# A change to a kernel

A Trainium2 kernel in Tile. Each change is traced through the code before it is run; then its result is given, and at the end why.

## The inputs

From the reference program:

~~~python
D_MODEL = 1024
BATCH = 1
SEQ = 256
DEPTH = 2
GRID_W = 64
CTX_LEN = 256
N_MIXERS = 3
D_FF = 2816
N_MOD = 9
ALPHA = (2 * DEPTH) ** 0.25
BETA = (8 * DEPTH) ** -0.25
LN_EPS = 1e-5
ML_INNER = 2 * D_MODEL
ML_HEADS = 4
ML_HEAD_DIM = ML_INNER // ML_HEADS
ML_QKV_BLOCK = 4
ML_CHUNK = 64
ML_CONV = 3
AT_HEADS = 16
AT_KV_HEADS = 4
AT_HEAD_DIM = 64
AT_WINDOW = 128
AT_BLOCK = 128
AT_SIDE_BLOCKS = -(-AT_WINDOW // AT_BLOCK)
ROPE_BASE = 10000.0
SC_WIDTH = 3
N_A = (DEPTH + 2) // N_MIXERS
N_B = (DEPTH + 1) // N_MIXERS
N_C = DEPTH // N_MIXERS
kernel_name = 'hybrid_mlstm_swa_shortconv_flow_backbone'
_drawn_inputs = setup_inputs
def setup_inputs(seed: int = 0) -> dict:
    key = jax.random.key(seed)
    ks = jax.random.split(key, 26)
    f32 = jnp.float32
    nrm = lambda k, shape, s: jax.random.normal(k, shape, f32) * s
    D, E, H, F = D_MODEL, ML_INNER, ML_HEADS, D_FF
    at_cols = (AT_HEADS + 2 * AT_KV_HEADS) * AT_HEAD_DIM
    ml_b_if = jnp.concatenate([nrm(ks[15], (N_A, 2, H), 0.1),
                               jnp.linspace(3.0, 6.0, H, dtype=f32) + nrm(ks[16], (N_A, 2, H), 0.1)], axis=-1)
    return {
        'x': nrm(ks[0], (BATCH, SEQ, D), 1.0),
        'c': nrm(ks[1], (BATCH, D), 1.0),
        'ctx': nrm(ks[2], (BATCH, CTX_LEN, D), 1.0),
        'c_ctx': nrm(ks[3], (D,), 1.0),
        'mod_w': nrm(ks[4], (DEPTH, D, N_MOD * D), 0.5 * D ** -0.5),
        'mod_b': nrm(ks[5], (DEPTH, N_MOD * D), 0.02),
        'ln_g': 1.0 + nrm(ks[6], (DEPTH, 3, D), 0.02),
        'ln_b': nrm(ks[7], (DEPTH, 3, D), 0.02),
        'ffn_w_in': nrm(ks[8], (DEPTH, 2, D, 2 * F), D ** -0.5),
        'ffn_w_out': nrm(ks[9], (DEPTH, 2, F, D), BETA * F ** -0.5),
        'ml_w_up': nrm(ks[10], (N_A, D, 2 * E), D ** -0.5),
        'ml_conv_w': nrm(ks[11], (N_A, ML_CONV, E), ML_CONV ** -0.5),
        'ml_conv_b': nrm(ks[12], (N_A, E), 0.02),
        'ml_w_qkv': nrm(ks[13], (N_A, 3, E // ML_QKV_BLOCK, ML_QKV_BLOCK, ML_QKV_BLOCK), ML_QKV_BLOCK ** -0.5),
        'ml_w_if': nrm(ks[14], (N_A, 2, 3 * E, 2 * H), 0.1 * (3 * E) ** -0.5),
        'ml_b_if': ml_b_if,
        'ml_skip': 1.0 + nrm(ks[17], (N_A, E), 0.02),
        'ml_norm_g': 1.0 + nrm(ks[18], (N_A, E), 0.02),
        'ml_w_down': nrm(ks[19], (N_A, E, D), BETA * E ** -0.5),
        'at_w_qkv': nrm(ks[20], (N_B, D, at_cols), D ** -0.5),
        'at_sink': nrm(ks[21], (N_B, AT_HEADS), 0.5),
        'at_w_o': nrm(ks[22], (N_B, AT_HEADS * AT_HEAD_DIM, D), BETA * (AT_HEADS * AT_HEAD_DIM) ** -0.5),
        'sc_w_in': nrm(ks[23], (N_C, D, 3 * D), D ** -0.5),
        'sc_conv_w': nrm(ks[24], (N_C, SC_WIDTH, D), SC_WIDTH ** -0.5),
        'sc_w_out': nrm(ks[25], (N_C, D, D), BETA * D ** -0.5),
    }
def setup_inputs(seed=0):
    import zlib
    import numpy as np
    out = dict(_drawn_inputs(seed))
    spreads = {}
    factors = {'mod_b': 3.791,
     'ml_conv_b': 7.44,
     'ml_w_if': 8.0,
     'ml_skip': 54.704,
     'ml_norm_g': 35.645,
     'at_sink': 64.0}
    for name, (base, spread) in spreads.items():
        noise = np.random.default_rng([zlib.crc32(name.encode()), seed]).standard_normal(out[name].shape)
        drawn = base * np.exp(spread * noise) if base else spread * noise
        out[name] = __import__('jax').numpy.asarray(drawn.astype(out[name].dtype))
    for name, factor in factors.items():
        out[name] = (out[name] * factor).astype(out[name].dtype)
    return out
~~~

## The kernel

This version passes the check below. Parts that the changes do not touch are left out, as marked.

~~~python
from contextlib import ExitStack
import numpy as np
import concourse.bass as bass
import concourse.tile as tile
from concourse import mybir
F32 = mybir.dt.float32
F32R = mybir.dt.float32r
BF16 = mybir.dt.bfloat16
I32 = mybir.dt.int32
U32 = mybir.dt.uint32
AF = mybir.ActivationFunctionType
ALU = mybir.AluOpType
AX = mybir.AxisListType
PSUM = bass.MemoryType.PSUM
D = 1024
F = 2816
KD = D // 128
ALPHA = 2.0 ** 0.5
EPS = 1e-5
C0, C1, ALL = slice(0, 256), slice(256, 512), slice(0, 512)
# ... lines 21 to 27 stand in the diff
class Norm:
    def __init__(s, k, gb, AB, halves):
        nc = k.nc
        s.k, s.gb, s.AB, s.halves = k, gb, AB, halves
        cols = slice(halves[0].start, halves[-1].stop)
        s.u = None if AB is None else k.new_u()
        s.ready = {cs.start: Ev() for cs in halves}
        s.a1, s.a2, s.sq = k.a(name="acc1"), k.a(name="acc2"), {}
        cp, sh = k.ps("shift"), k.a(name="shift")
        k.mm(cp[:, cols], k.ones[128], k.as_[0][:, cols], True, True)
        nc.scalar.activation(sh[:, cols], cp[:, cols], AF.Copy)
        for d in range(KD):
            nc.gpsimd.tensor_tensor(out=k.as_[d][:, cols], in0=k.as_[d][:, cols], in1=sh[:, cols], op=ALU.subtract)
        if AB is not None:
            s.ag = k.sp.tile([128, 2, 8], F32, tag="ag", name="ag", bufs=2)
            for t in range(2):
                nc.vector.tensor_scalar(out=s.ag[:, t], in0=gb[t], scalar1=ALPHA, scalar2=None, op0=ALU.mult)
    def add(s, d, cols):
        k, nc = s.k, s.k.nc
        r = k.as_[d][:, cols]
        if d == 0:
            nc.scalar.activation(s.a2[:, cols], r, AF.Square)
            return
        if d not in s.sq:
            s.sq = {d: k.a(name="sq")} if d < 6 else {**s.sq, d: k.a(name="sq")}
        sq = s.sq[d]
        nc.scalar.activation(sq[:, cols], r, AF.Square)
        eng = nc.vector if d >= 6 else nc.gpsimd
        eng.tensor_tensor(out=s.a1[:, cols], in0=(k.as_[0][:, cols] if d == 1 else s.a1[:, cols]), in1=r, op=ALU.add)
        eng.tensor_tensor(out=s.a2[:, cols], in0=s.a2[:, cols], in1=sq[:, cols], op=ALU.add)
    def finish(s, cs):
        k, nc = s.k, s.k.nc
        P = nc.gpsimd
        yield LAT[0] if cs == s.halves[0] else LAT[1]
        st = k.ps("stat")
        o = 256 - cs.start
        k.mm(st[:, cs], k.ones[1024], s.a1[:, cs], True, True)
        for n, a in enumerate((s.a1, s.a2)):
            for t in range(2):
                k.mm(st[:, o + 2 * n + t:o + 2 * n + t + 1], a[:, cs.start + 128 * t:cs.start + 128 * t + 128], k.ones1, False, True)
                k.T += 50
        mu = s.a1
        w = [k.sp.tile([128, 2], F32, tag=f"ln{n}", name="ln", bufs=2) for n in range(4)]
        with k.tc.high_priority(offset=400):
            nc.scalar.activation(w[0], st[:, o:o + 2], AF.Square)
            nc.scalar.activation(w[1], st[:, o + 2:o + 4], AF.Copy, bias=EPS)
            P.tensor_tensor(out=w[1], in0=w[1], in1=w[0], op=ALU.subtract)
            y = k.rsqrt(w[1], w[2], w[3])
        nc.scalar.activation(mu[:, cs], st[:, cs], AF.Copy)
        for d in range(KD):
            r = k.as_[d][:, cs]
            P.tensor_tensor(out=r, in0=r, in1=mu[:, cs], op=ALU.subtract)
        yield LAT[2]
        bc = k.ps("rstd")
        for t in range(2):
            k.mm(bc[:, cs.start + 128 * t:cs.start + 128 * t + 128], y[:, t:t + 1].to_broadcast([128, 128]), k.ident, t == 0, True)
        c = 0 if cs == C1 else 1
        s.ready[cs.start].t = k.T + (LAT[3] if cs == s.halves[0] else LAT[4])
        y = bc[:, cs]
        for d in range(KD):
            r = k.as_[d][:, cs]
            nc.vector.tensor_tensor(out=r, in0=r, in1=y, op=ALU.mult)
            if s.u is not None:
                A, B = s.AB
                k.modulate(r, A[:, d, c:c + 1], B[:, d, c:c + 1], cs, s.u[d], d % 2 == DV)
        if s.u is not None:
            for d in range(KD):
                r = k.as_[d][:, cs]
                nc.gpsimd.tensor_scalar(out=r, in0=r, scalar1=s.ag[:, 0, d:d + 1], scalar2=s.ag[:, 1, d:d + 1], op0=ALU.mult, op1=ALU.add)
class Kern:
    def __init__(k, tc, ins, out, es):
# ... lines 99 to 107 left out
        k.dp = pool("scr", 1, space=bass.MemoryType.DRAM)
        k.T = 0.0
# ... lines 110 to 115 left out
    def a(k, dt=F32, name="a"):
        return k.ap.tile([128, 512], dt, tag="a", name=name)
# ... lines 118 to 121 left out
    def spawn(k, gen, prio):
        k.tasks.append([prio, len(k.tasks), gen, k.T])
        k.tasks.sort(key=lambda t: t[:2])
    def drive(k):
        def due(x):
            if isinstance(x, Ev):
                return float("inf") if x.t is None else x.t
            if isinstance(x, (list, tuple)):
                return max(map(due, x))
            return x
        while any(t[0] < 100 for t in k.tasks):
            k.pump()
            now = [t for t in k.tasks if due(t[3]) <= k.T]
            fill = [t for t in now if t[0] >= 100]
            t = fill[0] if fill and (k.tokens > 0 or len(fill) == len(now)) else (now[0] if now else None)
            if t is None:
                k.T = min(due(t[3]) for t in k.tasks)
                assert k.T < float("inf"), "every task waits"
                continue
            try:
                x = next(t[2])
                t[3] = x if isinstance(x, (Ev, list, tuple)) else k.T + x
            except StopIteration:
                k.tasks.remove(t)
    def mm(k, out, lhsT, rhs, start, stop, tp=None, share=1):
        kw = {} if tp is None else {"tile_position": tp}
# ... lines 148 to 151 left out
        k.T += max(n * (4 if rhs.dtype == F32 else 1) / 2.4, 60.0) / share
    def tr(k, out, in_, p=128):
        k.nc.tensor.transpose(out, in_, k.ident[0:p, 0:p])
        k.T += 109
# ... lines 156 to 159 left out
    def plan_raw(k, load, items):
        r = {"load": load, "tile": None, "left": len(items), "at": None}
        k.plan.append(("raw", r))
        for it in items:
            k.plan.append(("w", r) + it)
    def pump(k, key=None):
        while k.p_raw < len(k.plan) and (k.plan[k.p_raw][0] == "w" or k.raws_out < N_RAW):
            kind, r = k.plan[k.p_raw][:2]
            if kind == "raw":
                r["tile"] = k.rp.tile([128, 2048], F32, tag="r", name="raw")
                r["load"](r["tile"])
                k.dma_t = max(k.dma_t, k.T) + 3000
# ... lines 172 to 174 left out
        while k.p_w < k.p_raw:
            e = k.plan[k.p_w]
            if e[0] == "w":
                r, name, n, split = e[1:]
                if k.w_out + n > W_CAP:
                    break
                if r["at"] > k.T and key is None:
                    break
                k.w_out += n
                k.parts[name] = (split(r["tile"]), n, max(k.T, r["at"]) + 1500)
# ... lines 185 to 190 left out
    def need(k, key):
        while key not in k.parts:
            was = (k.p_raw, k.p_w)
            k.pump(key)
            assert was != (k.p_raw, k.p_w), ("weights out of order", key, k.w_out, k.raws_out)
        parts, n, t = k.parts[key]
        if t > k.T:
            yield t - k.T
        return parts
# ... lines 200 to 211 stand in the diff
            k.nc.sync.dma_start(r[:, 0:1024 * n].rearrange("p (a b) -> p a b", a=8), w[:, c0:c0 + 128 * n].rearrange("(a p) c -> p a c", p=128))
        def split(i):
            return lambda r: [k.split(r[:, 0:1024 * n].rearrange("p (a b) -> p a b", a=8)[:, 4 * h:4 * h + 4, i * 128:i * 128 + 128], 4) for h in range(2)]
        k.plan_raw(load, [(name + (i,), 4, split(i)) for i in range(n)])
    def plan_tokmaj(k, name, w, c0):
        def load(r):
            k.nc.sync.dma_start(r.rearrange("p (a b) -> p a b", a=8), w[:, c0:c0 + 256].rearrange("(a p) c -> p a c", p=128))
        k.plan_raw(load, [(name, 8, lambda r: [k.split(r.rearrange("p (a b) -> p a b", a=8)[:, 2 * a:2 * a + 2, :], 2) for a in range(4)])])
    def plan_up(k, l, j, ms):
        w = k.i["ffn_w_in"][l, j]
        ms = list(ms)
        while ms:
            n = 2 if len(ms) > 1 and ms[0] % 2 == 0 else 1
            mark = len(k.plan)
            for s in range(2):
                k.plan_cols(("up", l, j, s, ms[0]), w, s * F + ms[0] * 128, n)
                for i in range(n):
                    k.key_up[l, j, ms[0] + i, s] = ("up", l, j, s, ms[0], i)
            seg = k.plan[mark:]
            raws, its = [e for e in seg if e[0] == "raw"], [e for e in seg if e[0] == "w"]
# ... lines 232 to 238 stand in the diff
                kn = min(6 if n > 8 else 8, n - r0)
                def load(r, r0=r0, kn=kn, dp=dp):
# ... lines 241 to 247 stand in the diff
        nc = k.nc
        k.par = k.c_([128, k.i["par"].shape[1]], "par")
        nc.sync.dma_start(k.par[:, 0:256], k.i["par"][:, 0:256])
        k.ident = k.c_([128, 128], "ident")
        nc.gpsimd.dma_start(k.ident, k.i["ident"])
        nc.gpsimd.dma_start(k.par[:, 256:], k.i["par"][:, 256:])
# ... lines 254 to 259 left out
        cs = k.c_([128, 16], "cs")
        nc.scalar.activation(cs, P(240, 16), AF.Silu)
        k.cw = k.c_([128, 8, 34], "cw")
        nc.vector.memset(k.cw, 0.0)
        nc.vector.tensor_copy(k.cw[:, :, 2:4], cs.rearrange("p (c t) -> p t c", c=2))
# ... lines 265 to 284 left out
    def mods(k, l, items):
        nc = k.nc
        raws = []
        def load(n):
# ... lines 289 to 292 left out
            k.dma_t = max(k.dma_t, k.T) + 1500
            raws.append((raw.rearrange("p (a b) -> p a b", a=4), k.dma_t + 2500))
        n = 2 * len(items)
        for i in range(min(N_MRAW, n)):
            load(i)
        acc = None
        for i in range(n):
            rv, t = raws[i]
            yield max(0.0, t - k.T)
            if acc is None:
# ... lines 303 to 308 left out
            if i + N_MRAW < n:
                load(i + N_MRAW)
        ev = k.a(name="mev")
        with k.tc.high_priority(offset=400):
            nc.scalar.activation(ev[:, 0:256], acc[:, 0:256], AF.Copy)
        yield 2000
        k.mod_out(l, items, ev)
    def mod_out(k, l, items, ev):
# ... lines 317 to 321 left out
        with k.tc.high_priority(offset=400):
            nc.vector.tensor_reduce(out=red, in_=tp[:, 0:256].rearrange("p (b g r) -> p b r g", b=2, g=4)[:, :, 0:4, :], axis=AX.X, op=ALU.add)
        for q, (j, c) in enumerate(items):
            nc.vector.tensor_tensor(out=k.mod[l][:, j, 2 * c:2 * c + 2, :], in0=red[:, :, 2 * q:2 * q + 2],
                                    in1=k.modb[l][:, j, 2 * c:2 * c + 2].unsqueeze(2).to_broadcast([128, 2, 2]), op=ALU.add)
    def mod_stream(k, todo):
        for l, js in todo:
            it = [(j, c) for j in js for c in range(4)]
            for n in range(0, len(it), 2):
                k.tokens = max(0, k.tokens - 1)
                yield from k.mods(l, it[n:n + 2])
                for j, c in it[n:n + 2]:
                    if c == 3:
                        k.mod_ev[l, j].t = k.T + 600
    def mod_wait(k, l, js):
        yield [k.mod_ev[l, j] for j in js]
    def coef(k, l, s, gb, name):
# ... lines 339 to 342 left out
        for c in range(2):
            nc.vector.scalar_tensor_tensor(out=A[:, :, c], in0=sc[:, :, c], scalar=1.0, in1=g, op0=ALU.add, op1=ALU.mult)
            nc.vector.scalar_tensor_tensor(out=B[:, :, c], in0=sc[:, :, c], scalar=1.0, in1=b, op0=ALU.add, op1=ALU.mult)
        nc.vector.tensor_tensor(out=B, in0=B, in1=sh, op=ALU.add)
        return A, B
    def gates(k, l, s, wt):
# ... lines 349 to 358 stand in the diff
        f = k.a(name="uf")
        if dve:
            nc.vector.tensor_scalar(out=f[:, cs], in0=n, scalar1=A, scalar2=B, op0=ALU.mult, op1=ALU.add)
        else:
            nc.scalar.activation(f[:, cs], n, AF.Identity, bias=B, scale=A)
        nc.scalar.activation(u[0][:, cs], f[:, cs], AF.Copy)
        nc.vector.tensor_tensor(out=u[1][:, cs], in0=f[:, cs], in1=u[0][:, cs].bitcast(F32), op=ALU.subtract)
    def new_u(k):
        return [(k.a(F32R, f"uh{t}"), k.a(F32R, f"ul{t}")) for t in range(KD)]
    def start(k, n0):
# ... lines 369 to 372 left out
        def load(c):
            fc = slice(c * 256, c * 256 + 256)
# ... lines 375 to 391 left out
        def products(c):
# ... lines 393 to 399 left out
            nc.scalar.activation(ev[:, 0:256], acc[:, 0:256], AF.Copy)
            return ev
        def streams(c):
            tok = raws[c][1]
            out = []
            for e in range(2):
# ... lines 406 to 410 left out
                nc.gpsimd.tensor_scalar(out=k.as_[2 * c + e], in0=x, scalar1=ALPHA, scalar2=None, op0=ALU.mult)
                out.append(x)
            return out
        def inputs(c, ev, xs):
            k.mod_out(0, [(0, c), (1, c)], ev)
            nc.vector.tensor_scalar(out=A[:, 2 * c:2 * c + 2], in0=k.mod[0][:, 1, 2 * c:2 * c + 2], scalar1=1.0, scalar2=None, op0=ALU.add)
            for e in range(2):
                d = 2 * c + e
                for cs, cd in ((C0, 1), (C1, 0)):
                    k.modulate(xs[e][:, cs], A[:, d, cd:cd + 1], k.mod[0][:, 0, d, cd:cd + 1], cs, u[d], e == 1)
        load(0)
        k.as_ = [k.a(name="as") for _ in range(KD)]
        u = k.u = k.new_u()
        A = k.c_([128, 8, 2], "A0")
        gv = [[k.ps("gv") for _ in range(2)] for _ in range(n0)]
        load(1)
        ev, xs = products(0), streams(0)
        inputs(0, ev, xs)
        for c in range(4):
            rv = raws[c][2]
            hl = []
            for i in range(4):
                a, s = divmod(i, 2)
                hi, lo = k.w(), k.w()
                nc.scalar.activation(hi[:, 0:W], rv[:, s, a, :], AF.Copy)
                nc.vector.tensor_tensor(out=lo[:, 0:W], in0=rv[:, s, a, :], in1=hi[:, 0:W].bitcast(F32), op=ALU.subtract)
                hl.append((hi, lo))
            if c < 3:
                ev, xs = products(c + 1), streams(c + 1)
            for i in range(4):
                a, s = divmod(i, 2)
                t = 2 * c + a
                for m in range(n0):
                    ms = slice(m * 128, (m + 1) * 128)
                    k.mm3(gv[m][s], (hl[i][0][:, ms], hl[i][1][:, ms]), u[t], t == 0, t == KD - 1)
# ... lines 446 to 448 left out
            if c < 2:
                load(c + 2)
        k.h0 = [k.glu(gv[m], ALL) for m in range(n0)]
    def glu(k, gv, cols):
        nc = k.nc
        sg = k.a(name="sg")
        nc.scalar.activation(sg[:, cols], gv[0][:, cols], AF.Silu)
        nc.vector.tensor_tensor(out=sg[:, cols], in0=sg[:, cols], in1=gv[1][:, cols], op=ALU.mult)
        return k.hilo(sg[:, cols], "h", cols)
    def apply(k, p, pc, u, cols):
        for t in range(KD):
            wh, wl = pc[t // 4]
            k.mm3(p[:, cols], (wh[:, t % 4], wl[:, t % 4]), (u[t][0][:, cols], u[t][1][:, cols]), t == 0, t == KD - 1)
            yield 0
    def g_up(k, l, j, u, ms, cols, h, pace=()):
        for m in ms:
            gv = []
            for s in range(2):
# ... lines 467 to 469 left out
                yield from k.apply(p, pc, u, cols)
                k.done(key)
                gv.append(p)
            h.append(k.glu(gv, cols))
            if m in pace:
                k.tokens += 1
    def g_first(k, l, j, n, norm, halves, h):
        gv = [[k.ps("gv") for _ in range(2)] for _ in range(n)]
        yield from k.g_heads([p for g in gv for p in g], [k.key_up[l, j, m, s] for m in range(n) for s in range(2)], norm, halves)
        cols = slice(halves[0].start, halves[-1].stop)
        for g in gv:
            h.append(k.glu(g, cols))
    def g_heads(k, ps, keys, norm, halves, more=None):
        u = norm.u
        for n, cs in enumerate(halves):
            yield norm.ready[cs.start]
            pcs = []
            for key in keys:
                pcs.append((yield from k.need(key)))
            for t in range(KD):
                for p, pc in zip(ps, pcs):
                    wh, wl = pc[t // 4]
                    k.mm3(p[:, cs], (wh[:, t % 4], wl[:, t % 4]), (u[t][0][:, cs], u[t][1][:, cs]), t == 0, t == KD - 1)
                    yield 0
# ... lines 494 to 507 stand in the diff
                    hh = h[t]
# ... lines 509 to 531 stand in the diff
        P.tensor_tensor(out=t, in0=y, in1=y, op=ALU.mult)
        P.tensor_tensor(out=t, in0=t, in1=v, op=ALU.mult)
        P.tensor_scalar(out=t, in0=t, scalar1=-0.5, scalar2=1.5, op0=ALU.mult, op1=ALU.add)
        P.tensor_tensor(out=y, in0=y, in1=t, op=ALU.mult)
        return y
    def g_ffn(k, l, j, u, s, halves, h0, mk_norm, pace0=(), pace1=()):
        cols = slice(halves[0].start, halves[-1].stop)
        h = list(h0)
        yield from k.g_up(l, j, u, range(len(h0), 12), cols, h, pace0)
        yield from k.mod_wait(l, [3 * s + 2])
        G = k.gates(l, s, 0.5)
        yield from k.g_down(("dn", l, j, 0), 12, h, G, halves)
        h = []
        yield from k.g_up(l, j, u, range(12, 22), cols, h, pace1)
        norm = yield from mk_norm()
        yield from k.g_down(("dn", l, j, 1), 10, h, G, halves, norm)
        return norm
    def plan_ffn_rest(k, l, j, n0):
        w = k.i["ffn_w_out"][l, j]
        k.plan_up(l, j, range(n0, 12))
        k.plan_down(("dn", l, j, 0), w[0:1536], 12)
        k.plan_up(l, j, range(12, 22))
        k.plan_down(("dn", l, j, 1), w[1536:2816], 10)
    def mk_norm(k, l, j, l2, s2, name, halves):
        def go():
            yield from k.mod_wait(l2, [3 * s2, 3 * s2 + 1])
            gb = (k.lng[l][j], k.lnb[l][j])
            return Norm(k, gb, k.coef(l2, s2, gb, name), halves)
        return go
    def plan_ml_setup(k):
        def load(s):
            return lambda r: k.nc.sync.dma_start(r[:, 0:1024], k.i["wif"][s])
        for s in range(3):
            k.plan_raw(load(s), [(("wif", s), 0, lambda r, s=s: k.ml_fold(r, s))])
    def ml_blocks(k):
# ... lines 567 to 571 left out
        V.tensor_tensor(out=tv, in0=bkr, in1=k.b3[0].unsqueeze(2).to_broadcast([128, 16, 4, 4]), op=ALU.mult)
        m = k.c_([128, 16, 4], "mqk")
        V.tensor_reduce(out=m, in_=tv, axis=AX.X, op=ALU.add)
        mh, ml = k.c_([128, 16, 4], "mqkh", F32R), k.c_([128, 16, 4], "mqkl", F32R)
        V.tensor_copy(mh, m)
        V.tensor_tensor(out=ml, in0=m, in1=mh.bitcast(F32), op=ALU.subtract)
# ... lines 578 to 582 left out
        for x, m in enumerate((k.trib, k.trif)):
            V.tensor_scalar(out=k.order[:, x, :], in0=m, scalar1=BIG, scalar2=-BIG, op0=ALU.mult, op1=ALU.add)
    def ml_fold(k, r, s):
# ... lines 586 to 588 left out
        V.tensor_tensor(out=pr, in0=rv, in1=k.b3[s].unsqueeze(3).to_broadcast([128, 16, 4, 16]), op=ALU.mult)
        q = k.a(name="gw")
        if s != 1:
            V.memset(q, 0.0)
            k.gw.append(q.rearrange("p (j g) -> p j g", g=32))
        o = q.rearrange("p (j g) -> p j g", g=32)[:, :, 0:16]
        V.tensor_reduce(out=o, in_=pr.rearrange("p j d g -> p j g d"), axis=AX.X, op=ALU.add)
        if s == 1:
            V.tensor_tensor(out=k.gw[0][:, :, 0:16], in0=k.gw[0][:, :, 0:16], in1=o, op=ALU.add)
    def blockdiag(k, compact, j0, dt, name):
        o = k.a(dt, name)
        src = compact[:, j0:j0 + 4, :]
        if src.dtype == F32R:
            src = src.bitcast(F32)
        k.nc.vector.tensor_tensor(out=o.rearrange("p (j n c) -> p j n c", j=4, c=4),
                                  in0=src.unsqueeze(2).to_broadcast([128, 4, 32, 4]),
                                  in1=k.mask4.unsqueeze(1).unsqueeze(3).to_broadcast([128, 4, 32, 4]), op=ALU.mult)
        return o
    def plan_ml(k):
        w = k.i["ml_w_up"]
        k.plan_cols(("xm", 0), w, 0, 2)
        k.plan_cols(("xm", 2), w, 256, 1)
        k.plan_cols(("xm", 3), w, 384, 1)
        for j in range(4, 16, 2):
# ... lines 613 to 620 stand in the diff
        for t in range(KD):
            w = (pc[t // 2][0][:, t % 2], pc[t // 2][1][:, t % 2])
            uh, ul = u[t][0][:, tok], u[t][1][:, tok]
            k.mm(o, uh, w[0], t == 0 and first, False)
            k.mm(o, uh, w[1], False, False)
            k.mm(o, ul, w[0], False, t == KD - 1)
            yield 0
    def g_ml_main(k, norm, G, mk_norm):
        u = norm.u
        yield norm.ready[0]
        xm = [k.ps("xm") for _ in range(3)]
        yield from k.g_heads(xm, [k.key_xm(j) for j in range(3)], norm, (C0, C1))
        for j in range(3):
            k.spawn(k.g_tile(j, xm[j]), 5)
        for d in range(KD):
            k.nc.gpsimd.dma_start(k.rs[d], k.as_[d])
        k.as_ = None
        del xm
        for j in range(3, 16):
# ... lines 640 to 642 left out
                yield k.tile_ev[j - 3]
            p = k.ps("xm")
            yield from k.apply(p, pc, u, ALL)
            k.done(key)
            k.spawn(k.g_tile(j, p), 5)
            del p
            if j in (7, 11):
                k.tokens += 1
        k.spawn(k.g_side_a(), 4)
        k.spawn(k.g_side_b(), 5)
        for q in range(8):
            pc = yield from k.need(("z", q))
            for tp in range(2):
                p = k.ps("z")
                for th in range(2):
                    tok = slice((2 * tp + th) * 128, (2 * tp + th + 1) * 128)
                    yield from k.tok_major(p[:, th * 256:(th + 1) * 256], u, tok, pc, th == 0)
                zt = k.a(name="zt")
                k.nc.scalar.activation(zt, p, AF.Tanh, scale=0.5)
# ... lines 662 to 675 stand in the diff
        h, jj = divmod(j, 4)
        if jj == 0:
            k.bd[h] = [k.blockdiag(x, 4 * h, F32R, "bm") for x in k.mq] + [k.blockdiag(k.b3[2], 4 * h, F32, "bv")]
        es = slice(jj * 128, (jj + 1) * 128)
        xm = k.a(name="xm")
        V.tensor_copy(xm, p)
        xc = k.a(name="xc")
        nc.scalar.activation(xc, p, AF.Copy, scale=k.convw[1][:, j:j + 1])
        del p
        x2, c2 = xm.rearrange("p (s t) -> p s t", s=2), xc.rearrange("p (s t) -> p s t", s=2)
        V.scalar_tensor_tensor(out=c2[:, :, 1:256], in0=x2[:, :, 0:255], scalar=k.convw[0][:, j:j + 1], in1=c2[:, :, 1:256], op0=ALU.mult, op1=ALU.add)
        V.scalar_tensor_tensor(out=c2[:, :, 0:255], in0=x2[:, :, 1:256], scalar=k.convw[2][:, j:j + 1], in1=c2[:, :, 0:255], op0=ALU.mult, op1=ALU.add)
        nc.scalar.activation(xc, xc, AF.Silu, bias=k.convb[:, j:j + 1])
        xcp = k.hilo(xc, "xc")
        sx = k.a(name="sx")
        nc.scalar.activation(sx, xc, AF.Copy, scale=k.skip[:, j:j + 1])
# ... lines 692 to 694 left out
        for t in range(4):
            k.mm(pv[:, t * 128:(t + 1) * 128], xm[:, t * 128:(t + 1) * 128], k.bd[h][2][:, es], t == 0, True)
        vt = k.a(name="vt")
        nc.scalar.activation(vt, pv, AF.Copy)
# ... lines 699 to 702 left out
        k.mm3(pq, (k.bd[h][0][:, es], k.bd[h][1][:, es]), xcp, True, True)
        qp = k.hilo(pq, "q")
# ... lines 705 to 707 left out
        if j % 2 == 1:
            if j == 1:
                k.gacc = k.ps("gacc")
            for g, (wv, x) in enumerate(k.gin):
# ... lines 712 to 716 left out
        if jj == 0:
            k.sb = [k.ps("S") for _ in range(3)]
        for t in range(4):
            o = k.sb[0][:, t * 256:(t + 1) * 256] if t < 2 else k.sb[t - 1]
            keys = slice(0, 256 if t < 2 else 512)
            tok = slice(t * 128, (t + 1) * 128)
            for n, (a, b) in enumerate(((0, 0), (0, 1), (1, 0))):
                k.mm(o, qp[a][:, tok], xcp[b][:, keys], jj == 0 and n == 0 and t != 1, jj == 3 and n == 2)
        if jj == 3:
            S = []
            for x in k.sb:
                s = k.a(name="S")
                nc.scalar.activation(s, x, AF.Copy, scale=512.0 ** -0.5)
                S.append(s)
# ... lines 731 to 733 left out
        k.tile_ev[j].t = k.T
    def g_gates(k):
# ... lines 736 to 739 left out
        nc.scalar.activation(ev, k.gacc, AF.Copy)
# ... lines 741 to 745 left out
        G = sm([4, 2, 2, 4], "G")
# ... lines 747 to 764 left out
        def run(x, t, c, rhs, w=nl):
# ... lines 766 to 790 left out
        view = lambda p: p[:, 0:256].rearrange("p (t x h) -> p t x h", t=4, x=2)[:, :, :, 0:4]
        k.nM, k.em = sm([4, 2, 4], "nM"), sm([4, 2, 4], "em")
        V.tensor_scalar(out=k.nM, in0=view(pm), scalar1=-1.0, scalar2=None, op0=ALU.mult)
        V.tensor_tensor(out=k.em, in0=k.nM, in1=view(pa), op=ALU.add)
        V.tensor_tensor(out=k.em, in0=k.em, in1=G[:, :, :, 0, :], op=ALU.subtract)
        nc.scalar.activation(k.em, k.em, AF.Exp)
    def g_weights(k, h):
        nc, V = k.nc, k.nc.vector
        ab, ad = [], []
        for x in range(2):
# ... lines 801 to 804 left out
            nc.scalar.activation(t, p, AF.Copy)
            nc.gpsimd.tensor_tensor(out=d.rearrange("p (t s) -> p t s", t=4), in0=t.rearrange("p (t s) -> p t s", t=4),
                                    in1=k.order[:, x, :].unsqueeze(1).to_broadcast([128, 4, 128]), op=ALU.add)
            ab.append(t)
            ad.append(d)
# ... lines 810 to 814 left out
        cr = lambda a, b: slice(a * 128, b * 128)
        def chain(t):
# ... lines 817 to 821 left out
            for x in range(2):
# ... lines 823 to 827 left out
                for n, sp in enumerate(reach[x, t]):
                    V.scalar_tensor_tensor(out=w[:, cr(*sp)], in0=w[:, cr(*sp)], scalar=1.0, in1=S[:, cr(*sp)], op0=ALU.mult, op1=ALU.mult,
                                           accum_out=den[:, x, n:n + 1])
                W.append(w)
            rc = k.sp.tile([128, 2], F32, tag="rc", name="rc", bufs=4)
            V.tensor_tensor(out=rc, in0=den[:, :, 0], in1=den[:, :, 1], op=ALU.add)
            V.scalar_tensor_tensor(out=rc, in0=rc, scalar=-1.0, in1=rc, op0=ALU.mult, op1=ALU.max)
# ... lines 835 to 839 left out
            nc.scalar.activation(full[:, al], full[:, al], AF.Copy, scale=rc[:, n:n + 1])
            for sp in spans:
                V.scalar_tensor_tensor(out=full[:, cr(*sp)], in0=part[:, cr(*sp)], scalar=rc[:, 1 - n:2 - n], in1=full[:, cr(*sp)], op0=ALU.mult, op1=ALU.add)
# ... lines 843 to 848 left out
        pT = [k.ps("AT") for _ in range(3)]
        for t in range(4):
            for s in range(2 if t < 2 else 4):
                o = pT[s][:, t * 128:(t + 1) * 128] if s < 2 else pT[2][:, (s - 2) * 256 + (t - 2) * 128:(s - 2) * 256 + (t - 1) * 128]
                k.tr(o, A[t][:, s * 128:(s + 1) * 128])
            del A[t]
            if t < 2:
                A[t + 2] = chain(t + 2)
            else:
                ab = ad = None
            yield 3500
        k.AT[h].v = [k.hilo(p, "AT") for p in pT]
        k.AT[h].t = k.T + 2500
        k.S[h] = None
    def g_head(k, h):
        nc, V = k.nc, k.nc.vector
        E = slice(h * 512, (h + 1) * 512)
        v, hz = [], []
# ... lines 867 to 877 stand in the diff
            hz.append(z)
        yield 3000
        st = k.sp.tile([128, 4, 6], F32, tag="bst", name="bst", bufs=2)
        mv = k.sp.tile([128, 4, 2], F32, tag="bmv", name="bmv", bufs=2)
        for t in range(4):
            p = k.ps("h")
            ns = 2 if t < 2 else 4
            for s in range(ns):
                c = slice(t * 128, (t + 1) * 128) if s < 2 else slice((s - 2) * 256 + (t - 2) * 128, (s - 2) * 256 + (t - 1) * 128)
                i = s if s < 2 else 2
                k.mm3(p, (AT[i][0][:, c], AT[i][1][:, c]), v[s], s == 0, s == ns - 1)
                yield 0
            z = hz[t]
            V.scalar_tensor_tensor(out=z, in0=z, scalar=1.0, in1=p, op0=ALU.add, op1=ALU.mult)
            V.bn_stats(out=st[:, t], in_=z)
            V.bn_aggr(out=mv[:, t], in_=st[:, t])
        del p, AT, v
        k.AT[h].v = None
        ve = k.sp.tile([128, 4], F32, tag="ve", name="ve", bufs=2)
        V.tensor_scalar(out=ve, in0=mv[:, :, 1], scalar1=4 * EPS, scalar2=None, op0=ALU.add)
        rs = k.rsqrt(ve, *(k.sp.tile([128, 4], F32, tag="rsn", name="rsn", bufs=4) for _ in range(2)))
        for t in range(4):
            V.tensor_scalar(out=hz[t], in0=hz[t], scalar1=mv[:, t, 0:1], scalar2=rs[:, t:t + 1], op0=ALU.subtract, op1=ALU.mult)
        yield 6000
        for jj in range(4):
            j = 4 * h + jj
            x = k.a(name="xl")
            nc.sync.dma_start(x, k.xs[j])
            p = k.ps("hT")
            for t in range(4):
                k.tr(p[:, t * 128:(t + 1) * 128], hz[t][:, jj * 128:(jj + 1) * 128])
            V.scalar_tensor_tensor(out=x, in0=p, scalar=k.normg[:, j:j + 1], in1=x, op0=ALU.mult, op1=ALU.add)
            k.hn[j].v = k.hilo(x, "hn")
            k.hn[j].t = k.T + 3000
            yield 0
    def g_side_a(k):
        yield from k.g_gates()
        yield from k.g_weights(0)
# ... lines 916 to 931 stand in the diff
        k.gin, k.bd, k.S, k.gacc = [], {}, {}, None
# ... lines 933 to 939 stand in the diff
        k.plan_cols(("k",), w, 1024, 2)
        k.plan_tokmaj(("v",), w, 1280)
        for gp in range(2):
            for kh in range(2):
                def load(r, kh=kh, gp=gp):
                    k.nc.sync.dma_start(r.rearrange("p (a b) -> p a b", a=4),
                                        w[kh * 512:(kh + 1) * 512, gp * 512:(gp + 1) * 512].rearrange("(a p) c -> p a c", p=128))
                def split(a):
                    def go(r):
                        src = r[:, a * 512:(a + 1) * 512].rearrange("p (g r c) -> p r g c", g=2, r=4)
                        hi, lo = k.w(), k.w()
                        h4, l4 = (x.rearrange("p (r g c) -> p r g c", g=2, r=4) for x in (hi, lo))
                        k.nc.scalar.activation(h4, src, AF.Copy)
                        k.nc.vector.tensor_tensor(out=l4, in0=src, in1=h4.bitcast(F32), op=ALU.subtract)
                        return hi, lo
                    return go
                k.plan_raw(load, [(("q", gp, 4 * kh + a), 2, split(a)) for a in range(4)])
        k.plan_down(("wo",), k.i["at_w_o"], 8)
    def rope(k, f, n, ev):
        nc, V = k.nc, k.nc.vector
        w = slice(512 - 256 * n, 512)
# ... lines 961 to 966 left out
        V.tensor_tensor(out=r3(t[:, w]), in0=r3(p[:, w]), in1=sin, op=ALU.mult)
        nc.gpsimd.tensor_tensor(out=r3(f[:, w]), in0=r3(f[:, w]), in1=cos, op=ALU.mult)
        V.tensor_tensor(out=f[:, w], in0=f[:, w], in1=t[:, w], op=ALU.add)
        ev.v = k.hilo(f, "rp")
        ev.t = k.T + 4000
    def g_attention(k, norm, G, mk_norm):
# ... lines 973 to 984 left out
        V.tensor_scalar(out=k.nsink, in0=k.sink, scalar1=-1.0, scalar2=None, op0=ALU.mult)
# ... lines 986 to 988 left out
        def vals(n, t):
            w = (pcv[t // 2][0][:, t % 2], pcv[t // 2][1][:, t % 2])
            for th in range(2):
                o, tok = pv[n][:, th * 256:(th + 1) * 256], slice((2 * n + th) * 128, (2 * n + th + 1) * 128)
                k.mm(o, u[t][0][:, tok], w[0], t == 0 and th == 0, False)
                k.mm(o, u[t][0][:, tok], w[1], False, False)
                k.mm(o, u[t][1][:, tok], w[0], False, t == KD - 1)
        yield from k.g_heads(pk, [("k", 0), ("k", 1)], norm, (C0, C1), vals)
        k.done(("v",))
        k.kt, k.v = [Ev(), Ev()], []
        for p in pv:
            f = k.a(name="v")
            nc.scalar.activation(f, p, AF.Copy)
            k.v += [f[:, 0:256], f[:, 256:512]]
        for j, p in enumerate(pk):
            f = k.a(name="kf")
            nc.scalar.activation(f, p, AF.Copy)
            k.spawn(k.rope(f, 1, k.kt[j]), 3)
        del pk, pv, p, f
        k.qs = [[Ev(), Ev()], [Ev(), Ev()]]
        k.o = [Ev() for _ in range(8)]
        k.spawn(k.g_units(), 5)
# ... lines 1011 to 1024 left out
        norm.u = u = None
        yield from k.mod_wait(1, [5])
        G = G()
        norm = yield from mk_norm()
        yield from k.g_down(("wo",), 8, k.o, G, (C1,), norm)
        return norm
    def g_units(k):
        nc, V = k.nc, k.nc.vector
        units = [(gp, rp, x, qt, r2) for gp in range(2) for rp in range(2) for x in range(2) for qt in range(2) for r2 in range(2)]
        live = {}
# ... lines 1035 to 1058 left out
        def turn(i):
            gp, rp, x, qt, r2 = units[i]
            e = live.pop(i)[0]
            p = k.ps("pT")
# ... lines 1063 to 1066 left out
            for n in range(2):
                dst = pts[r2][n].rearrange("p (t q) -> p t q", t=2)[:, :, qt * 128:(qt + 1) * 128]
                src = p[:, n * 256:(n + 1) * 256].rearrange("p (t q) -> p t q", t=2)
# ... lines 1070 to 1085 left out
        todo = None
        yield [k.kt[0], k.qs[0][0]]
        for i in range(n + 4):
# ... lines 1089 to 1095 left out
            if todo is not None:
                yield max(0.0, todo[1] - k.T)
                values(todo[0])
                todo = None
                yield 0
            if 0 <= i - 3 < n:
                yield max(0.0, live[i - 3][2] + 4500 - k.T)
                turn(i - 3)
                if units[i - 3][3:] == (1, 1):
                    todo = (i - 3, k.T + 1200)
# ... lines 1106 to 1108 left out
    def finish(k, gb):
        nc = k.nc
        g, b = gb
        for d in range(KD):
            nc.scalar.activation(k.as_[d][:, C1], k.as_[d][:, C1], AF.Identity, scale=g[:, d:d + 1], bias=b[:, d:d + 1])
        for t in range(2):
            for hd in range(2):
                p = k.ps("out")
                for q in range(4):
                    k.tr(p[:, q * 128:(q + 1) * 128], k.as_[4 * hd + q][:, 256 + t * 128:384 + t * 128])
                f = k.a(name="out")
                nc.vector.tensor_copy(f, p)
                nc.sync.dma_start(k.out[t * 128:(t + 1) * 128, hd * 512:(hd + 1) * 512], f)
    def g_all(k):
        BOTH = (C0, C1)
        gb = lambda l, j: (k.lng[l][j], k.lnb[l][j])
        norm = yield from k.g_ffn(0, 0, k.u, 0, BOTH, k.h0, k.mk_norm(0, 0, 0, 1, "cB", BOTH), (5, 6, 7, 8, 9, 10), ())
        k.u = k.h0 = None
        norm = yield from k.g_mlstm(norm, lambda: k.gates(0, 1, 1.0), k.mk_norm(0, 1, 0, 2, "cA", BOTH))
# ... lines 1128 to 1132 left out
        norm = yield from k.g_attention(norm, lambda: k.gates(1, 1, 1.0), k.mk_norm(1, 1, 1, 2, "cB", (C1,)))
        h = []
        yield from k.g_first(1, 1, 2, norm, (C1,), h)
        def last():
            return Norm(k, gb(1, 2), None, (C1,))
            yield
        norm = yield from k.g_ffn(1, 1, norm.u, 2, (C1,), h, last)
        yield norm.ready[256]
    def run(k):
        with k.tc.manual_schedule(engines={mybir.EngineType.PE, mybir.EngineType.SP}):
            k.setup()
            todo = [(0, (2, 3, 4, 5, 6, 7, 8)), (1, tuple(range(9)))]
# ... lines 1145 to 1213 left out
~~~

## The check

Each version is built for the chip and then run in the instruction-level simulator with its race detector on. The run must end, and the outputs must be finite and agree with the reference within bounds. A version can fail by a data race, a semaphore race, a deadlock, NaN or inf, wrong values, a read of memory that it has not written, or a refusal by the build. The simulator fills memory that was never written with NaN and refuses most reads of bytes that still belong to an earlier tile. Tile gives a tile its slot at its first write; tiles of one tag take their slots in the order in which the code first writes them, while other ready work may be reordered; a deadlock over slots is found when the kernel is built.

## Change 1, to the kernel above

~~~diff
--- before.py
+++ after.py
@@ -21,7 +21,8 @@
 N_ACT, N_W, N_RAW, N_MRAW, W_CAP = 54, 22, 4, 2, 20
 BIG = 1e30
 DV = 2
-LAT = (2800, 4500, 3300, 2300, 2600)
+MLP = (2,)
+LAT = (2300,4000,3600,2600,3000)
 class Ev:
     def __init__(s, t=None):
         s.t = t
@@ -200,12 +201,12 @@
     def done(k, *keys):
         for key in keys:
             k.w_out -= k.parts.pop(key)[1]
-    def split(k, view, n):
+    def split(k, view, n, pool=False):
         hi, lo = k.w(), k.w()
         w = view.shape[-1]
         h, l = (x[:, 0:n * w].rearrange("p (a b) -> p a b", a=n) for x in (hi, lo))
         k.nc.scalar.activation(h, view, AF.Copy)
-        k.nc.vector.tensor_tensor(out=l, in0=view, in1=h.bitcast(F32), op=ALU.subtract)
+        (k.nc.gpsimd if pool else k.nc.vector).tensor_tensor(out=l, in0=view, in1=h.bitcast(F32), op=ALU.subtract)
         return h, l
     def plan_cols(k, name, w, c0, n, raw_only=False):
         def load(r):
@@ -232,7 +233,7 @@
             its.sort(key=lambda e: (e[2][-1], e[2][3]))
             k.plan[mark:] = raws + its
             ms = ms[n:]
-    def plan_down(k, name, w, n):
+    def plan_down(k, name, w, n, pool=()):
         for dp in range(4):
             r0 = 0
             while r0 < n:
@@ -241,7 +242,7 @@
                     k.nc.sync.dma_start(r[:, 0:256 * kn].rearrange("p (a b) -> p a b", a=kn),
                                         w[r0 * 128:(r0 + kn) * 128, dp * 256:dp * 256 + 256].rearrange("(a p) c -> p a c", p=128))
                 def split(a, kn=kn):
-                    return lambda r: k.split(r[:, 0:256 * kn].rearrange("p (a b) -> p a b", a=kn)[:, a:a + 2, :], 2)
+                    return lambda r: k.split(r[:, 0:256 * kn].rearrange("p (a b) -> p a b", a=kn)[:, a:a + 2, :], 2, a in pool)
                 k.plan_raw(load, [(name + (dp, r0 + a), 2, split(a)) for a in range(0, kn, 2)])
                 r0 += kn
     def setup(k):
@@ -349,10 +350,10 @@
         G = k.c_([128, 8, 2], f"gate{l}{s}")
         k.nc.vector.tensor_scalar(out=G, in0=k.mod[l][:, 3 * s + 2], scalar1=wt, scalar2=None, op0=ALU.mult)
         return G
-    def hilo(k, src, name, cols=ALL):
+    def hilo(k, src, name, cols=ALL, pool=False):
         hi, lo = k.a(F32R, name + "h"), k.a(F32R, name + "l")
         k.nc.scalar.activation(hi[:, cols], src, AF.Copy)
-        k.nc.vector.tensor_tensor(out=lo[:, cols], in0=src, in1=hi[:, cols].bitcast(F32), op=ALU.subtract)
+        (k.nc.gpsimd if pool else k.nc.vector).tensor_tensor(out=lo[:, cols], in0=src, in1=hi[:, cols].bitcast(F32), op=ALU.subtract)
         return hi, lo
     def modulate(k, n, A, B, cs, u, dve):
         nc = k.nc
@@ -494,14 +495,31 @@
                 if more:
                     more(n, t)
         k.done(*keys)
-    def g_down(k, name, n, h, G, halves, norm=None):
+    def g_down(k, name, n, h, G, halves, norm=None, sweep=False):
         nc = k.nc
-        for dp in range(4):
-            last = norm is not None and dp == 3
+        runs = [(c,) for c in halves]
+        if norm is None:
+            todo = [(dp, tuple(halves)) for dp in range(4)]
+        elif sweep:
+            todo = [(dp, run) for run in runs for dp in range(4)]
+        else:
+            todo = [(dp, tuple(halves)) for dp in range(3)] + [(3, run) for run in runs]
+        for i, (dp, run) in enumerate(todo):
+            alone = norm is not None and len(run) == 1
+            later = alone and run[0] != halves[0]
+            free = not any(x[0] == dp for x in todo[i + 1:])
+            cols = slice(run[0].start, run[-1].stop)
             ys = [k.ps("y"), k.ps("y")]
-            runs = [(c,) for c in halves] if last else [tuple(halves)]
-            for run in runs:
-                cols = slice(run[0].start, run[-1].stop)
+            def out(e):
+                d = 2 * dp + e
+                with k.tc.high_priority(offset=300 if later and dp == 3 else 0):
+                    for cs in run:
+                        c = 0 if cs == C1 else 1
+                        nc.vector.scalar_tensor_tensor(out=k.as_[d][:, cs], in0=ys[e][:, cs], scalar=G[:, d, c:c + 1],
+                                                       in1=k.as_[d][:, cs], op0=ALU.mult, op1=ALU.add)
+                    if norm:
+                        norm.add(d, cols)
+            for es in ((0,), (1,)) if alone and not later and dp == 3 else ((0, 1),):
                 for t in range(n):
                     key = name + (dp, t - t % 2)
                     pc = yield from k.need(key)
@@ -509,23 +527,16 @@
                     if isinstance(hh, Ev):
                         yield hh
                         hh = hh.v
-                    for e in range(2):
+                    for e in es:
                         k.mm3(ys[e][:, cols], tuple(x[:, t % 2, e * 128:(e + 1) * 128] for x in pc), (hh[0][:, cols], hh[1][:, cols]), t == 0, t == n - 1)
-                    if t % 2 == 1 and run == runs[-1]:
+                    if t % 2 == 1 and free and es[-1] == 1:
                         k.done(key)
                     yield 0
-                for e in range(2):
-                    d = 2 * dp + e
-                    with k.tc.high_priority(offset=300 if last and run[0] != halves[0] else 0):
-                        for cs in run:
-                            c = 0 if cs == C1 else 1
-                            nc.vector.scalar_tensor_tensor(out=k.as_[d][:, cs], in0=ys[e][:, cs], scalar=G[:, d, c:c + 1],
-                                                           in1=k.as_[d][:, cs], op0=ALU.mult, op1=ALU.add)
-                        if norm:
-                            norm.add(d, cols)
+                for e in es:
+                    out(e)
                     yield 0
-                if last:
-                    k.spawn(norm.finish(run[0]), 1)
+            if alone and dp == 3:
+                k.spawn(norm.finish(run[0]), 1)
     def rsqrt(k, v, y, t):
         P = k.nc.gpsimd
         P.tensor_tensor(out=y, in0=v, in1=k.mhalf[:, 0:v.shape[1]], op=ALU.pow)
@@ -613,8 +624,8 @@
             k.plan_cols(("xm", j), w, j * 128, 2)
         for q in range(8):
             k.plan_tokmaj(("z", q), w, 2048 + q * 256)
-        for hp in range(2):
-            k.plan_down(("mld", hp), k.i["ml_w_down"][hp * 1024:(hp + 1) * 1024], 8)
+        for h in range(4):
+            k.plan_down(("mld", h), k.i["ml_w_down"][h * 512:(h + 1) * 512], 4, MLP)
     def key_xm(k, j):
         return ("xm", j, 0) if j in (0, 2, 3) else ("xm", 0, 1) if j == 1 else ("xm", j - j % 2, j % 2)
     def tok_major(k, o, u, tok, pc, first):
@@ -662,14 +673,20 @@
                 k.nc.scalar.dma_start(k.zs[2 * tp:2 * tp + 2, :, q * 256:(q + 1) * 256].rearrange("t p c -> p t c"),
                                       zt.rearrange("p (t c) -> p t c", t=2))
             k.done(("z", q))
+            if q % 2:
+                k.z_ev[q // 2].t = k.T + 4000
         norm.u = u = None
-        k.z_ev.t = k.T
+        k.as_ = [k.a(name="as") for _ in range(KD)]
+        for d in range(KD):
+            k.nc.sync.dma_start(k.as_[d], k.rs[d])
         yield from k.mod_wait(0, [5])
         G = G()
-        yield k.hn[0]
-        yield from k.g_down(("mld", 0), 8, k.hn[0:8], G, (C0, C1))
-        norm = yield from mk_norm()
-        yield from k.g_down(("mld", 1), 8, k.hn[8:16], G, (C0, C1), norm)
+        norm = None
+        for h in range(4):
+            if h == 3:
+                norm = yield from mk_norm()
+            yield k.hn[4 * h]
+            yield from k.g_down(("mld", h), 4, k.hn[4 * h:4 * h + 4], G, (C0, C1), norm, True)
         return norm
     def g_tile(k, j, p):
         nc, V = k.nc, k.nc.vector
@@ -867,11 +884,10 @@
         for s in range(4):
             f = k.a(name="vf")
             nc.sync.dma_start(f, k.vs[s, :, E])
-            v.append(f)
-        yield k.AT[h]
+            v.append(k.hilo(f, "v", pool=True))
+        f = None
+        yield [k.AT[h], k.z_ev[h]]
         AT = k.AT[h].v
-        v = [k.hilo(f, "v") for f in v]
-        f = None
         for t in range(4):
             z = k.a(name="zl")
             nc.sync.dma_start(z, k.zs[t, :, E])
@@ -916,16 +932,11 @@
         yield from k.g_weights(1)
         yield k.hn[3]
         yield from k.g_weights(2)
-        yield k.hn[11]
+        yield k.hn[7]
         yield from k.g_weights(3)
     def g_side_b(k):
-        yield k.z_ev
-        k.as_ = [k.a(name="as") for _ in range(KD)]
         for h in range(4):
             yield from k.g_head(h)
-            if h == 0:
-                for d in range(KD):
-                    k.nc.sync.dma_start(k.as_[d], k.rs[d])
     def g_mlstm(k, norm, G, mk_norm):
         for n, shape in (("zs", [4, 128, 2048]), ("vs", [4, 128, 2048]), ("xs", [16, 128, 512]), ("rs", [8, 128, 512])):
             setattr(k, n, k.dp.tile(shape, F32, tag=n, name=n))
@@ -933,7 +944,7 @@
         k.tile_ev = [Ev() for _ in range(16)]
         k.AT = [Ev() for _ in range(4)]
         k.hn = [Ev() for _ in range(16)]
-        k.z_ev = Ev()
+        k.z_ev = [Ev() for _ in range(4)]
         return (yield from k.g_ml_main(norm, G, mk_norm))
     def plan_at(k):
         w = k.i["at_w_qkv"]
~~~

### Trace

1. Hunks in order.
 - `LAT` gets new numbers and `MLP = (2,)` is added: pacing, and a tuple of split offsets.
 - `split` and `hilo` take `pool`: the subtraction may run on GpSimd (tags for `k.w()` and "a").
 - `plan_down` passes `a in pool`.
 - `g_down` is rebuilt around `todo`, with `sweep`. It touches two `ys` PSUM tiles, `k.as_`, `norm.add`, `k.done` and the spawn of `finish`.
 - `plan_ml` plans four "mld" groups of 4 row blocks instead of two of 8.
 - `g_ml_main` sets `z_ev[q // 2]`, allocates and reloads `k.as_`, and makes four `g_down` calls.
 - `g_head` splits `v` before waiting for `AT` and `z_ev[h]`.
 - `g_side_a` starts `g_weights(3)` at `hn[7]`. `g_side_b` loses its wait and the `as_` reload.
 - `z_ev` becomes a list of four.

2. Are the GpSimd operands legal? `split` reads `r` and `h`, both SBUF. `hilo(f, "v", pool=True)` reads `f`, an SBUF tile loaded from `k.vs`. The Trainium skill's PSUM page forbids GpSimd any PSUM operand, and none appears here. The other callers, such as `k.hilo(p, "AT")` and `k.hilo(pq, "q")` with PSUM sources, keep `pool=False`. Closed by those calls.

3. Weight keys. With `n = 4`, `kn = min(8, 4 - 0) = 4` and `a` = 0, 2, so the keys are `("mld", h, dp, 0)` and `("mld", h, dp, 2)`. `g_down` asks for `name + (dp, t - t % 2)`, which gives 0, 0, 2, 2. `h[t*128*4 …]`: head h owns inner rows 512h to 512h+511, and `w[h * 512:(h + 1) * 512]` matches `k.hn[4*h:4*h+4]`. The names and rows agree.

4. Could the sweep exhaust the weight slots? For h = 3, `todo` is (0..3, C0), then (0..3, C1). `free` is false for the first four entries, so all 4 × 2 keys of 2 tiles stay held: 16 tiles. `W_CAP` is 20 and `N_W` is 22. In the C1 pass each dp releases its own keys. No cycle.

5. The `g_down` loop for other callers. For the FFN with norm and both halves, dp 0..2 take ALL, then (3, C0) and (3, C1). On (3, C0) the e groups are (0,) and (1,), and `free` is false because (3, C1) follows. With halves `(C1,)` and a norm every entry has `len(run) == 1`. `later` is false, so only dp 3 splits by e, and `done` fires only when `es[-1] == 1`. `out` is called before `ys`, `run` or `dp` is rebound, so the late-bound closure reads the right values. `finish` is spawned once per half.

6. `ys` and `has_written`. In the (dp, C0) pass each `ys` is a fresh tile, and one bank holds one group. The e split uses separate tiles. No group clears another's bits.

7. `Norm.add` in the sweep. C0 runs d = 0..7, leaving `sq = {5, 6, 7}`. At C1, d = 1 is absent, so `sq` becomes `{1}`; d = 6 and 7 are made anew. Each `sq[:, cols]` is written by ACT before it is read. `finish(C0)` changes only C0 columns while C1 sums are added. Correct.

8. Order and source of the reloads. `k.rs` is stored from `as_` before the z loop, and the reload comes later. `zs` columns of head h come from q = 2h and 2h+1, stored before `z_ev[q // 2].t` is set. `vs` columns of head 0 come from tiles 0..3, long before `g_side_b` is spawned. Tile orders each DRAM pair. `k.as_` exists before the first `g_down` and before `mk_norm`.

9. Slots of tag "a", 54 of them (`N_ACT`). Formerly `g_side_b` began with `yield k.z_ev`, so no head ran while `u` (16 tiles) was live, and `g_weights(2)` with its `yield k.hn[3]` also came after z. Now heads run inside the z loop. Can the live set pass 54? A slot is free only after the last access. The last access of `u` is the q = 7 matmul, and the last access of `hn[0..3]` is in `g_down(("mld", 0), …)`, which is coded after the z loop.

10. Per-unit counts:
 - `u` 16; `hn` 2 per j, 8 per head.
 - `v` as hi/lo 8; `AT` 3 hi/lo pairs, 6; `hz` 4.
 - `S` 3 per unfinished head.
 - inside `g_weights`: `ab` and `ad` 4 (their allocation is left out), and about 3 for the two `W` plus the remaining `A`.
 - `zt` 1.

11. The former peak as a check of the counts. Head 1 beside `g_weights(2)` gives as 8 + hn 8 + v 8 + AT 6 + hz 4 + S 6 + 7 = 47. Head 3's `v` beside `g_weights(3)` gives as 8 + hn 24 + v 8 + S 3 + 7 = 50. Both fit in 54.

12. Timing in `k.T`. One z step is 2 × 2 × 8 × 3 = 96 matmuls of 256 columns at 107 ns, 10.2 µs. Eight take 82 µs, and the side work on PE pushes the end past 100 µs. With G for the gates, `g_weights(0)` has six `yield 3500`, so AT[0] comes near G + 24. Head 0 takes 3 µs, then 36 matmuls of 512 columns (7.7 µs), 6 µs, transposes and 3 µs, so hn[3] is due near G + 46. Head 1 ends near G + 65. For G up to about 30 µs both fall inside the z loop. Main's priority and the yields in the gates are left out.

13. A middle trip, head 1 with `g_weights(2)` while z runs: u 16 + hn 8 + v 8 + AT 6 + hz 4 + S 6 + 7 + zt 1 = 56. A later trip, head 2 after `z_ev[2]` (q = 5 done, about 84 µs) with `g_weights(3)` released by `yield k.hn[7]`: 16 + 16 + 8 + 6 + 4 + 3 + 7 + 1 = 61. Both exceed 54.

14. Is an excess only a delay? PE order is fixed by `manual_schedule`. The 55th tile, say a `W`, feeds transposes coded before the remaining z matmuls, and those matmuls must run before `u` is released. `hn[0..3]` is released only by `g_down` further on. The slot therefore waits on PE work that stands behind the work needing the slot. That is a cycle.

15. PSUM beside this: ys 2 or z 1, head 1 and AT 3. The same set met `g_down` formerly, so no new peak shows.

16. Weighing. Indices, operands, weight slots and the norm sums hold. The one place that does not close is tag "a": removing `yield k.z_ev` lets `hn`, `v`, `hz` and the later `g_weights` pile up while `u` still holds 16 slots. The counts reach 56 to 61 against 54, subject to unseen allocations and pacing. The forecast is a slot deadlock found at build.

Verdict before the run: it deadlocks (chance of passing: 40 in 100).

### Result

The version deadlocked.

~~~text
DeadlockException: Deadlock detected!
Tile ag_13753 (needed by I-13754, InstTensorScalarPtr from kernel.py::45) is waiting for a slot of tag 'ag' (without tag= or offset=, a tile's tag is its name) of pool 'small' (bufs=2); all of that tag's slots are held by ag_10588, ag_7696.
Tile w_6904 (needed by I-6906, InstActivation from kernel.py::208) is waiting for a slot of tag 'w' (without tag= or offset=, a tile's tag is its name) of pool 'wts' (bufs=22); all of that tag's slots are held by w_6287, w_6288, w_6291, w_6292, w_6295, w_6296, w_6299, w_6300, w_6303, w_6304, w_6307, w_6308, w_6672, w_6673, w_6676, w_6677, w_6680, w_6681, w_6684, w_6685, w_6900, w_6901.
Tile W_6467 (needed by I-6469, InstActivation from kernel.py::844) is waiting for a slot of tag 'a' of pool 'acts' (bufs=54); all of that tag's slots are held by ATh_6436, ATh_6440, ATh_6444, ATl_6437, ATl_6441, ATl_6445, S_5026, S_5028, S_5030, W_6464, ab_6451, ab_6458, ad_6452, ad_6459, hnh_5910, hnh_5922, hnh_5934, hnh_5946, hnh_6338, hnh_6350, hnh_6362, hnh_6378, hnl_5911, hnl_5923, hnl_5935, hnl_5947, hnl_6339, hnl_6351, hnl_6363, hnl_6379, uh0_2841, uh1_2843, uh2_2845, uh3_2847, uh4_2849, uh5_2851, uh6_2853, uh7_2855, ul0_2842, ul1_2844, ul2_2846, ul3_2848, ul4_2850, ul5_2852, ul6_2854,  [cut]
If the tiles on a line above must be live at the same time, raise bufs= for their tag or give some of them another tag.
  line 1221, in kernel: with tile.TileContext(nc) as tc, ExitStack() as es:
~~~

## Trying a fix

Step 13's later trip, closed by step 14's cycle: W_6467 of tag 'a' (54) waits during likely g_weights(3). Printed holders are ATh/ATl 6, S 3, W 1, ab/ad 4, hnh/hnl 16, uh/ul 15; the list is cut, likely ul7 and head 2's eight v tiles.

~~~diff
--- before.py
+++ after.py
@@ -933,8 +933,10 @@
         yield k.hn[3]
         yield from k.g_weights(2)
-        yield k.hn[7]
+        yield [k.hn[7], k.z_ev[3]]
         yield from k.g_weights(3)
     def g_side_b(k):
         for h in range(4):
+            if h == 2:
+                yield k.z_ev[3]
             yield from k.g_head(h)
     def g_mlstm(k, norm, G, mk_norm):
~~~

Head 2 and g_weights(3) now follow the last z matmul and the reload of as_, so u's 16 slots give way to 8. The late peak becomes as 8, hn 16, v 8, AT 6, hz 4, S 3 and weights 7: 52 of 54. Head 1 beside g_weights(2) keeps the order that this build got past. Risks are unseen tiles in that margin, PSUM, and a later fault in the sweep; the 'w' and 'ag' lines look secondary. Chance of passing: 66 in 100.

The patched version passed the check.

The patched version passed, so the two waits on `k.z_ev[3]` cure the slot deadlock with `N_ACT`, `N_W` and `W_CAP` unchanged; it was not run on a chip. The forecast's 52 and its reading of `g_weights(3)` rest on left-out lines, and the pass does not prove them. Head 2, its `v` prefetch and `g_weights(3)` give up their overlap with z; heads 0 and 1 may keep theirs. Neither hunk was tested alone, so one may be more order than needed.

## Why change 1 failed

The rule that decides the case is the check's: a tile takes its slot at its first write, in the order in which the code writes the tiles of its tag. A wait for a slot is only a delay while its release does not depend on the waiting work. Before the change, `yield k.z_ev` at the head of `g_side_b` kept every head behind the last read of `u`, and `yield k.hn[11]` held `g_weights(3)` back further.

On a chip. The build stops while the instructions are being ordered, so no program exists and nothing reaches a chip.

The trace in hindsight. The forecast was right. Step 9 decided it, with 13 and 14. Step 13's later trip is the one that struck; its 61 is a would-be demand, since 54 is the cap. Its middle trip did not stop the build: two heads of `hn` and only three `S` tiles are held, so `g_weights(2)` had already finished. Its count of 56 was too high, its overlap did not occur, or its excess was only a delay. The patched version leaves that pair of tasks as it was and passes.

Step 9's remark that `g_weights(2)` formerly came after z also holds, since `hn[3]` comes from head 0 and head 0 waited for `k.z_ev`. Step 3's "`h[t*128*4 …]`" quotes no printed line; the code reads `hh = h[t]`. Step 11 counts `v` as 8 beside the former `g_weights(3)`. The old `g_head` held only the four loaded `f` tiles until `yield k.AT[h]` returned and split them afterwards, so that sum is 46, not 50.

Step 12 rested on guessed gate timing, and step 10 on left-out `ab`/`ad` allocations; the message confirms four of those. The `w` and `ag` waiters were consequences: they went away with the tag "a" fault, while `N_W`, `W_CAP` and the two `ag` slots stayed as they were.

To carry over. When a change removes a wait that kept a producer out of a loop, add up the shared tag's live tiles inside that loop, counting those whose last reader is coded after it.
